# A change to a kernel

A Trainium2 kernel in Tile for eight cores. Each change is traced through the code before it is run; then its result is given, and at the end why.

## The inputs

From the reference program:

~~~python
D_MODEL = 1024
BATCH = 1
SEQ = 512
DEPTH = 1
CHUNK = 64
Q_BLOCK = 128
FOX_HEADS = 8
FOX_HEAD_DIM = 64
FOX_WIDTH = FOX_HEADS * FOX_HEAD_DIM
DIFF_HEADS = 4
DIFF_HALF_DIM = 64
DIFF_HEAD_DIM = 2 * DIFF_HALF_DIM
DIFF_WIDTH = DIFF_HEADS * DIFF_HEAD_DIM
MIX_WIDTH = FOX_WIDTH + DIFF_WIDTH
IN_COLS = 3 * FOX_WIDTH + FOX_HEADS + 3 * DIFF_WIDTH
PEER_HEADS = 8
PEER_N_KEYS = 128
PEER_N_EXPERTS = PEER_N_KEYS * PEER_N_KEYS
PEER_HALF_DIM = 128
PEER_QUERY_DIM = 2 * PEER_HALF_DIM
PEER_TOPK = 16
PEER_TOKEN_BLOCK = 128
RMS_EPS = 1e-6
kernel_name = "hybrid_fox_diffattn_peer_block"
_drawn_inputs = setup_float32
def setup_float32(seed: int = 0) -> dict:
    key = jax.random.key(0)
    ks = jax.random.split(key, 17)
    f32 = jnp.float32
    n = lambda k, shape, sc: jax.random.normal(k, shape, f32) * sc
    return {
        "x": n(ks[0], (BATCH, SEQ, D_MODEL), 1.0),
        "norm1_g": 1.0 + n(ks[1], (DEPTH, D_MODEL), 0.02),
        "w_in": n(ks[2], (DEPTH, D_MODEL, IN_COLS), D_MODEL ** -0.5),
        "b_f": 2.5 + n(ks[3], (DEPTH, FOX_HEADS), 0.5),
        "lambda_q1": n(ks[4], (DEPTH, DIFF_HALF_DIM), 0.1),
        "lambda_k1": n(ks[5], (DEPTH, DIFF_HALF_DIM), 0.1),
        "lambda_q2": n(ks[6], (DEPTH, DIFF_HALF_DIM), 0.1),
        "lambda_k2": n(ks[7], (DEPTH, DIFF_HALF_DIM), 0.1),
        "subln_g": 1.0 + n(ks[8], (DEPTH, DIFF_HEAD_DIM), 0.02),
        "w_out": n(ks[9], (DEPTH, MIX_WIDTH, D_MODEL), MIX_WIDTH ** -0.5),
        "norm2_g": 1.0 + n(ks[10], (DEPTH, D_MODEL), 0.02),
        "peer_w_q": n(ks[11], (DEPTH, D_MODEL, PEER_HEADS * PEER_QUERY_DIM), D_MODEL ** -0.5),
        "peer_sub_keys": n(ks[12], (DEPTH, PEER_HEADS, 2, PEER_N_KEYS, PEER_HALF_DIM), PEER_HALF_DIM ** -0.5),
        "peer_u": n(ks[13], (DEPTH, PEER_N_EXPERTS, D_MODEL), D_MODEL ** -0.5),
        "peer_v": n(ks[14], (DEPTH, PEER_N_EXPERTS, D_MODEL), 0.5),
        "final_g": 1.0 + n(ks[15], (D_MODEL,), 0.02),
    }
def setup_float32(seed=0):
    import zlib
    import numpy as np
    out = dict(_drawn_inputs(seed))
    spreads = {}
    factors = {}
    for name, (base, spread) in spreads.items():
        noise = np.random.default_rng([zlib.crc32(name.encode()), seed]).standard_normal(out[name].shape)
        drawn = base * np.exp(spread * noise) if base else spread * noise
        out[name] = __import__('jax').numpy.asarray(drawn.astype(out[name].dtype))
    for name, factor in factors.items():
        out[name] = (out[name] * factor).astype(out[name].dtype)
    return out
def setup_inputs():
    return {k: jnp.asarray(v).astype(jnp.bfloat16) for k, v in setup_float32(0).items()}
~~~

## The kernel

This version passes the check below.

~~~python
from concourse import mybir
import concourse.bass as bass
import ml_dtypes
from contextlib import ExitStack
import numpy as np
ALU = mybir.AluOpType
AF = mybir.ActivationFunctionType
BF = mybir.dt.bfloat16
F32 = mybir.dt.float32
U32 = mybir.dt.uint32
F16 = mybir.dt.float16
EPS = 1e-6
BIG = 3e38
NEG = -1e30
ALL = [list(range(8))]
RECTS = ((0, 1, 16), (1, 2, 8), (2, 4, 5), (4, 8, 3), (8, 16, 1))
NCAND = sum((b - a) * n for a, b, n in RECTS)
def input_shard_spec():
    s = ("core_a", "core_b", "hbm")
    return {
        "b_f": (None, s),
        "w_out": (None, None, s),
        "norm2_g": (None, s),
        "peer_w_q": (None, None, s),
        "peer_sub_keys": (None, s, None, None, None),
        "peer_u": (None, s, None),
        "peer_v": (None, s, None),
    }
def _consts():
    bf = ml_dtypes.bfloat16
    t = np.arange(128)
    tri = np.where(t[None, :] >= t[:, None], -8.0, 0.0).astype(np.float32)
    neg = np.where(np.arange(128)[None, :] > np.arange(128)[:, None], NEG, 0.0).astype(bf)
    u = np.arange(128) % 16
    s = np.arange(128) // 16
    sel = np.zeros((128, 8, 128), np.float32)
    for k in range(8):
        for p in range(128):
            sel[p, k, 16 * k + p % 16] = 1.0
    exp8 = (s[None, :] == np.arange(8)[:, None]).astype(bf)
    dbias = np.zeros((8, 128, 768), np.float32)
    for r in range(8):
        head, par = r // 2, r % 2
        slope = 2.0 ** (-2 * (head + 1))
        for tile, off, n in ((par, 0, 256), (3 - par, 256, 512)):
            q = tile * 128 + np.arange(128)[:, None]
            k = np.arange(n)[None, :]
            b = -8.0 * slope * np.abs(q - k)
            dbias[r, :, off:off + n] = np.where(k // 64 <= q // 64, b, NEG)
    m2 = (u[:, None] == u[None, :]).astype(np.float32) / 1024.0
    cb = np.zeros((128, 384), bf)
    cb[:, 0:128] = np.eye(128)
    cb[:, 128:256] = neg
    cb[0:8, 256:384] = exp8
    return dict(cb=cb, tri=tri, m2=m2, sel=sel.astype(bf), dbias=dbias)
def kernel(tc, ins, outs):
    with tc.manual_schedule():
        _kernel(tc, ins, outs)
def _kernel(tc, ins, outs):
    nc = tc.nc
    V, S, T, P = nc.vector, nc.scalar, nc.tensor, nc.gpsimd
    dram = {k: nc.inline_tensor(v, name="c_" + k) for k, v in _consts().items()}
    X = mybir.AxisListType.X
    stack = ExitStack()
    block = {}
    def open_exchanges(dsts):
        stack.close()
        block["cc"] = stack.enter_context(tc.collective(replica_groups=ALL, shared_outs=dsts, sems=len(dsts)))
        block["n"] = 0
    def exchange(dst, src, pat, rearrange=False, **kw):
        cc = block["cc"]
        sem = cc.sems[block["n"]]
        block["n"] += 1
        kw["rearrange" if rearrange else "repeat"] = pat
        inc = cc.remote_dma_broadcast_einops(dst, src, remote_sem=sem, **kw)
        cc.wait_inc(sem, inc, acquire=[dst])
    AG = "R p f -> S p R f"
    with tc.sbuf_pool(name="sb", bufs=1) as sb, tc.psum_pool(name="ps", bufs=1) as ps:
        cnt = [0]
        def bank(tag="a", bufs=4, shape=(128, 512), dt=F32):
            cnt[0] += 1
            return ps.tile(list(shape), dt, name=f"ps{cnt[0]}", tag=tag, bufs=bufs)
        def f2(name, shape=(128, 512), dt=F32):
            cnt[0] += 1
            return sb.tile(list(shape), dt, name=f"{name}_{cnt[0]}", tag="f2", bufs=8)
        def big(name, shape=(128, 8, 512)):
            return sb.tile(list(shape), BF, name=name, tag="t8", bufs=4)
        def small(name, n, dt=F32, bufs=4):
            cnt[0] += 1
            return sb.tile([128, n], dt, name=f"{name}_{cnt[0]}", tag=name, bufs=bufs)
        xT = big("xT")
        cb = sb.tile([128, 384], BF, name="cb")
        S.dma_start(cb[:], dram["cb"][:, :])
        S.dma_start(xT[:], ins["x"][0], transpose=True)
        S.preload_act_table_set("natural_log_exp_and_others")
        rows = sb.tile([8, 128], BF, name="rows")
        P.dma_start(rows[:], ins["norm1_g"][0].rearrange("(k p) -> k p", p=128))
        pid = nc.sync.partition_id()
        warm = sb.tile([128, 512], BF, name="warm")
        V.memset(warm[:], 0.0)
        ones = sb.tile([128, 128], BF, name="ones")
        V.memset(ones[:], 1.0)
        mean1024 = sb.tile([128, 128], BF, name="mean1024")
        V.memset(mean1024[:], 1.0 / 1024)
        mean128 = sb.tile([128, 128], BF, name="mean128")
        V.memset(mean128[:], 1.0 / 128)
        warm_bank = ["g", 2]
        def keep_warm(n):
            junk = bank(*warm_bank)
            for _ in range(n):
                T.matmul(junk[:], lhsT=ones[:], rhs=warm[:], start=True, stop=True)
        pt_ = T.partition_id()
        sp0 = (pt_ % 2) * 128
        sp1 = 384 - (pt_ % 2) * 128
        keep_warm(4)
        ident, neg, exp8 = cb[:, 0:128], cb[:, 128:256], cb[0:8, 256:384]
        bfc = sb.tile([128, 1], BF, name="bfc")
        P.dma_start(bfc[:], ins["b_f"][0:1, :].to_broadcast([128, 1]))
        lamr = sb.tile([128, 4, 64], BF, name="lamr")
        for i, k in enumerate(("lambda_q1", "lambda_k1", "lambda_q2", "lambda_k2")):
            P.dma_start(lamr[:, i, :], ins[k][0:1, :].to_broadcast([128, 64]))
        rows2 = sb.tile([2, 128], BF, name="rows2")
        P.dma_start(rows2[0:1, :], ins["norm2_g"][0:1, :])
        P.dma_start(rows2[1:2, :], ins["subln_g"][0:1, :])
        fg8 = sb.tile([8, 128], BF, name="fg8")
        P.dma_start(fg8[:], ins["final_g"].rearrange("(k p) -> k p", p=128))
        W = sb.tile([128, 8, 577], BF, name="W", tag="w9", bufs=2)
        w = ins["w_in"][0]
        tri = sb.tile([128, 128], F32, name="tri")
        dmask = sb.tile([128, 768], F32, name="dmask", tag="eq", bufs=1)
        def load_w(*parts):
            for o, src, n in parts:
                nc.sync.dma_start(W[:, :, o:o + n], w[:, bass.ds(src, n)].rearrange("(k p) c -> p k c", p=128))
        load_w((576, pid + 1536, 1), (0, pid * 64, 64), (64, pid * 64 + 512, 64), (256, (pid // 2) * 128 + 2056, 128))
        nc.sync.dma_start(tri[:], dram["tri"][:, :])
        load_w((128, (pid // 2) * 128 + 1544, 128), (384, pid * 64 + 1024, 64), (448, (pid // 2) * 128 + 2568, 128))
        nc.sync.dma_start(dmask[:], dram["dbias"][bass.ds(pid, 1)].rearrange("a p f -> (a p) f"))
        wof = sb.tile([128, 8, 128], BF, name="wof")
        for t in range(2):
            nc.sync.dma_start(wof[t * 64:(t + 1) * 64], ins["w_out"][0][0:512, :].rearrange("(h p) c -> p h c", p=64))
        wod = sb.tile([128, 4, 128], BF, name="wod")
        nc.sync.dma_start(wod[:], ins["w_out"][0][512:1024, :].rearrange("(h p) c -> p h c", p=128))
        skT = sb.tile([128, 256], BF, name="skT")
        nc.sync.dma_start(skT[:], ins["peer_sub_keys"][0, 0].rearrange("a k c -> (a k) c"), transpose=True)
        UT = [sb.tile([128, 8, 512], BF, name=f"UT{r}", tag="uv", bufs=5) for r in range(4)]
        def load_u(r, a=0, b=512):
            nc.sync.dma_start(UT[r][:, :, a:b], ins["peer_u"][0][r * 512 + a:r * 512 + b, :], transpose=True)
        load_u(0)
        load_u(1, 0, 128)
        wq = sb.tile([128, 8, 256], BF, name="wq")
        def load_wq():
            V.memset(wq[:, :, 0:1], 0.0)
            nc.sync.dma_start(wq[:], ins["peer_w_q"][0].rearrange("(k p) c -> p k c", p=128))
        sel = sb.tile([128, 8, 128], BF, name="sel")
        m2 = sb.tile([128, 128], F32, name="m2")
        Vt = [sb.tile([128, 4, 1024], BF, name=f"Vt{r}", tag="uv", bufs=5) for r in range(4)]
        def load_v(r, tiles=range(4)):
            if r < 3:
                V.memset(Vt[r][:, tiles[0], 0:1], 0.0)
            for j in tiles:
                i = r * 4 + j
                nc.sync.dma_start(Vt[r][:, j, :], ins["peer_v"][0][i * 128:(i + 1) * 128, :])
            if r == 1:
                nc.sync.dma_start(sel[:], dram["sel"][:, :, :])
                nc.sync.dma_start(m2[:], dram["m2"][:, :])
        onef = sb.tile([128, 128], F32, name="onef")
        V.memset(onef[:], 1.0)
        vv = sb.tile([128, 4, 256], BF, name="vv")
        V.memset(vv[:, :, 0:64], 1.0)
        epst = sb.tile([128, 1], F32, name="epst")
        V.memset(epst[:], EPS)
        pv = V.partition_id()
        def rstd_of(out, mean_square):
            S.activation(out, mean_square, AF.Ln, bias=epst[0:out.shape[0], :])
            S.activation(out, out, AF.Exp, scale=-0.5)
        pt = bank("s", 2)
        T.matmul(pt[:, 0:8], lhsT=rows[:], rhs=ident[0:8, 0:8], start=True, stop=True)
        keep_warm(13)
        gcol = sb.tile([128, 10], F32, name="gcol")
        V.tensor_copy(gcol[:, 0:8], pt[:, 0:8])
        sq = big("sq")
        rbp = bank("s", 2)
        rb = f2("rb")
        xg = big("xg")
        def gain(k):
            V.tensor_scalar(xg[:, k, :], xT[:, k, :], gcol[:, k:k + 1], None, ALU.mult)
        def square(k, eng):
            if eng is S:
                S.activation(sq[:, k, :], xT[:, k, :], AF.Square)
            else:
                eng.tensor_tensor(sq[:, k, :], xT[:, k, :], xT[:, k, :], ALU.mult)
        for k in range(8):
            gain(k)
        for k in (6, 7):
            square(k, P)
        for k in range(8):
            if k < 4:
                square(k, S)
            elif k < 6:
                square(k, V)
        iotj = sb.tile([128, 128, 16], BF, name="iotj")
        P.iota(iotj[:], [[1, 128], [0, 16]], base=0, channel_multiplier=0, allow_small_or_imprecise_dtypes=True)
        iotc = sb.tile([128, NCAND, 16], BF, name="iotc")
        P.iota(iotc[:], [[1, NCAND], [0, 16]], base=0, channel_multiplier=0, allow_small_or_imprecise_dtypes=True)
        identf = sb.tile([128, 128], F32, name="identf")
        V.tensor_copy(identf[:], ident)
        ident16 = sb.tile([128, 128], F16, name="ident16")
        V.tensor_copy(ident16[:], ident)
        pqk = bank()
        pf = bank("g", 2)
        T.matmul(pf[:, 0:12], lhsT=ones[:], rhs=warm[:, 0:12], start=True, stop=False, skip_group_check=True)
        def forget(ks):
            for k in ks:
                for tt in range(4):
                    T.matmul(pf[:, tt:tt + 1], lhsT=xg[:, k, tt * 128:(tt + 1) * 128], rhs=W[:, k, 576:577], start=False,
                             stop=(k == 7), skip_group_check=True)
        def qk(ks):
            for k in ks:
                T.matmul(pqk[:], lhsT=W[:, k, 0:128], rhs=xg[:, k, :], start=(k == 0), stop=(k == 7))
        def sums(ks):
            for k in ks:
                for tt in range(4):
                    T.matmul(pf[:, 8 + tt:9 + tt], lhsT=sq[:, k, tt * 128:(tt + 1) * 128], rhs=mean1024[:, 0:1], start=False,
                             stop=(k == 5), skip_group_check=True)
        forget((0, 1))
        sums((0,))
        forget((2, 3))
        sums((1,))
        forget((4, 5))
        sums((6, 2))
        forget((6, 7))
        qk(range(1))
        sums((3, 7, 4, 5))
        rc = sb.tile([128, 4], F32, name="rc")
        rstd_of(rc[:], pf[:, 8:12])
        scratch = sb.tile([128, 2304], F32, name="scratch", tag="w9", bufs=2)
        gate, cpr = scratch[:, 0:512], scratch[:, 512:1024]
        zf = sb.tile([128, 4], F32, name="zf")
        V.tensor_tensor(zf[:], pf[:, 0:4], rc[:], ALU.mult)
        V.tensor_scalar(zf[:], zf[:], bfc[:, 0:1], None, ALU.add)
        az = sb.tile([128, 4], F32, name="az")
        V.scalar_tensor_tensor(az[:], zf[:], -1.0, zf[:], ALU.mult, ALU.max)
        S.activation(az[:], az[:], AF.Exp, scale=-1.0)
        S.activation(az[:], az[:], AF.Ln, bias=1.0)
        dgr = scratch[:, 1280:1792].rearrange("p (a f) -> p a f", a=4)
        dgh = dgr.bitcast(BF).rearrange("p a (c f) -> p a c f", c=2)
        for t in range(4):
            V.tensor_scalar(dgh[:, t, 0, :], identf[:], rc[:, t:t + 1], None, ALU.mult)
        for t in range(4):
            V.scalar_tensor_tensor(dgh[:, t, 1, :], identf[:], rc[:, t:t + 1], dgh[:, t, 0, :], ALU.mult, ALU.subtract)
        def project_in(p, o, ks=range(8)):
            for k in ks:
                T.matmul(p[:], lhsT=W[:, k, o:o + 128], rhs=xg[:, k, :], start=(k == 0), stop=(k == 7))
        qk(range(1, 8))
        pdk, pdq = bank(), bank()
        project_in(pdk, 256, range(4))
        for t in range(4):
            for c in range(2):
                T.matmul(rbp[:, t * 128:(t + 1) * 128], lhsT=ones[:], rhs=dgh[:, t, c, :], start=(c == 0), stop=(c == 1))
        S.activation(rb[:], rbp[:], AF.Copy)
        project_in(pdk, 256, range(4, 8))
        qT = sb.tile([64, 512], BF, name="qT")
        kT = sb.tile([64, 512], BF, name="kT")
        sgcol = sb.tile([128, 1], F32, name="sgcol")
        lamt = sb.tile([128, 1], F32, name="lamt")
        lam = lamt[:, 0:1]
        lj = scratch[:, 1024:1152].rearrange("p (a b) -> p a b", a=2)
        l2 = sb.tile([128, 2], F32, name="l2")
        for i in range(2):
            P.tensor_tensor(lj[:, i, :], lamr[:, 2 * i, :], lamr[:, 2 * i + 1, :], ALU.mult)
        V.tensor_reduce(l2[:], lj, X, ALU.add)
        for t, o in enumerate((sp0, sp1)):
            for k in range(8):
                T.matmul(pdq[:, t * 128:(t + 1) * 128], lhsT=W[:, k, 128:256], rhs=xg[:, k, bass.ds(o, 128)], start=(k == 0), stop=(k == 7))
        pt2 = bank("g", 2)
        T.matmul(pt2[:, 0:2], lhsT=rows2[:], rhs=ident[0:2, 0:2], start=True, stop=True)
        lf = sb.tile([128, 8], F32, name="lf")
        V.scalar_tensor_tensor(lf[:, 0:4], zf[:], 0.0, az[:], ALU.min, ALU.subtract)
        V.tensor_scalar(lf[:, 5:6], lf[:, 0:1], -8.0, None, ALU.mult)
        for i in (1, 2):
            V.scalar_tensor_tensor(lf[:, 5 + i:6 + i], lf[:, i:i + 1], -8.0, lf[:, 4 + i:5 + i], ALU.mult, ALU.add)
        for tt in range(4):
            sl = slice(tt * 128, (tt + 1) * 128)
            if tt % 2:
                S.activation(cpr[:, sl], tri[:], AF.Identity, scale=lf[:, tt:tt + 1], bias=lf[:, 4 + tt:5 + tt])
            else:
                V.tensor_scalar(cpr[:, sl], tri[:], lf[:, tt:tt + 1], lf[:, 4 + tt:5 + tt] if tt else 0.0, ALU.mult, ALU.add)
        V.tensor_tensor(qT[:], pqk[0:64, :], rb[0:64, :], ALU.mult)
        V.tensor_tensor(kT[:], pqk[64:128, :], rb[64:128, :], ALU.mult)
        kd = sb.tile([128, 512], BF, name="kd")
        V.tensor_tensor(kd[:], pdk[:], rb[:], ALU.mult)
        qd = sb.tile([128, 2, 128], BF, name="qd")
        sl0 = (pv % 2) * 128
        sl1 = 384 - (pv % 2) * 128
        V.tensor_tensor(qd[:, 0, :], pdq[:, 0:128], rb[:, bass.ds(sl0, 128)], ALU.mult)
        V.tensor_tensor(qd[:, 1, :], pdq[:, 128:256], rb[:, bass.ds(sl1, 128)], ALU.mult)
        V.tensor_copy(gcol[:, 8:10], pt2[:, 0:2])
        V.tensor_scalar(sgcol[:], gcol[:, 9:10], 1.0 - 0.2, None, ALU.mult)
        S.activation(l2[:], l2[:], AF.Exp)
        nb2 = {"a": 4, "s": 2, "g": 2}
        fsp, fes, dsp, dps, dfs, dgs_, tps, pvs = {}, {}, {}, {}, {}, {}, {}, {}
        pT0 = sb.tile([128, 3, 128], BF, name="pT0", tag="Gs", bufs=2)
        pT1 = sb.tile([128, 4, 2, 128], BF, name="pT1", tag="Gs", bufs=2)
        def val(tt, tag):
            pvs[tt] = bank(tag, nb2[tag])
            for k in range(8):
                T.matmul(pvs[tt][:, 0:192], lhsT=xg[:, k, tt * 128:(tt + 1) * 128], rhs=W[:, k, 384:576], start=(k == 0), stop=(k == 7))
        def val_out(tt):
            S.activation(vv[:, tt, 64:256], pvs[tt][:, 0:192], AF.Copy, scale=rc[:, tt:tt + 1])
        def fox_scores(tt, tag):
            n = (tt + 1) * 128
            fsp[tt] = sp = bank(tag, nb2[tag])
            T.matmul(sp[:, 0:n], lhsT=qT[:, tt * 128:n], rhs=kT[:, 0:n], start=True, stop=False, skip_group_check=True)
            T.matmul(sp[:, tt * 128:n], lhsT=ident, rhs=neg, start=False, stop=True, skip_group_check=True)
        def diff_scores(s_, n, tag):
            for c in range(2):
                dsp[s_, c] = bank(tag, nb2[tag])
                T.matmul(dsp[s_, c][:, 0:n], lhsT=qd[c * 64:(c + 1) * 64, s_, :], rhs=kd[c * 64:(c + 1) * 64, 0:n], start=True, stop=True)
        def fox_max(tt):
            n = (tt + 1) * 128
            e = f2(f"ef{tt}")
            st = small("st", 4, bufs=8)
            V.tensor_tensor_reduce(out=e[:, 0:n], in0=fsp[tt][:, 0:n], in1=gate[:, 0:n], scale=-0.125, scalar=BIG, op0=ALU.add, op1=ALU.min,
                                   accum_out=st[:, 0:1])
            fes[tt] = e, st
        def fox_exp(tt):
            n = (tt + 1) * 128
            e, st = fes[tt]
            fes[tt] = pb = small("pb", 512, BF, 4)
            S.activation(pb[:, 0:n], e[:, 0:n], AF.Exp, scale=-1.0, bias=st[:, 0:1])
        def diff_max(s_, c, n, off):
            e = f2(f"ed{s_}{c}")
            st = small("st", 4, bufs=8)
            V.tensor_tensor_reduce(out=e[:, 0:n], in0=dsp[s_, c][:, 0:n], in1=dmask[:, off:off + n], scale=-0.125, scalar=BIG,
                                   op0=ALU.add, op1=ALU.min, accum_out=st[:, 0:1])
            dfs[s_, c] = e, st
        def diff_exp(s_, c, n):
            e, st = dfs[s_, c]
            dps[s_, c] = p = f2(f"pd{s_}{c}", (128, 512), F16)
            S.activation(p[:, 0:n], e[:, 0:n], AF.Exp, scale=-1.0, bias=st[:, 0:1], accum_out=st[:, 1:2])
        def diff_scale(s_):
            for c in range(2):
                st = dfs[s_, c][1]
                V.reciprocal(st[:, 2:3], st[:, 1:2])
                dgs_[s_, c] = d = small("dg16", 128, F16, 4)
                if c:
                    V.tensor_tensor(st[:, 2:3], st[:, 2:3], lam, ALU.mult)
                V.tensor_scalar(d[:], ident16[:], st[:, 2:3], None, ALU.mult)
        def fox_transpose(tt, tp, o):
            for kb in range(tt + 1):
                T.transpose(tp[:, o + kb, :], fes[tt][:, kb * 128:(kb + 1) * 128], ident)
        exs = [sb.tile([128, 256], BF, name=f"exs{h}") for h in range(2)]
        exg = [sb.tile([128, 8, 256], BF, name=f"exg{h}", tag="Gr", bufs=4) for h in range(2)]
        ops, pds, ods, rsds, osqs = {}, {}, {}, {}, {}
        def fox_av(h, tag):
            ops[h] = op = bank(tag, nb2[tag])
            if h == 0:
                T.matmul(op[:, 0:256], lhsT=vv[:, 0, 0:128], rhs=pT0[:, 0:2, :], start=True, stop=False, skip_group_check=True)
                T.matmul(op[:, 128:256], lhsT=vv[:, 1, 0:128], rhs=pT0[:, 2, :], start=False, stop=True, skip_group_check=True)
            else:
                for kb in range(4):
                    lo = 0 if kb < 3 else 1
                    T.matmul(op[:, lo * 128:256], lhsT=vv[:, kb, 0:128], rhs=pT1[:, kb, lo:2, :], start=(kb == 0), stop=(kb == 3),
                             skip_group_check=True)
        def fox_inv(h):
            op = ops[h]
            oz = sb.tile([128, 256], F32, name=f"oz{h}", tag="oz", bufs=1)
            S.activation(oz[64:128, 0:256], op[0:64, 0:256], AF.Ln)
            S.activation(oz[64:128, 0:256], oz[64:128, 0:256], AF.Exp, scale=-1.0)
            ops[h] = op, oz
        def fox_norm(h):
            op, oz = ops[h]
            for t in range(2):
                sl = slice(t * 128, (t + 1) * 128)
                V.tensor_tensor(exs[h][t * 64:(t + 1) * 64, 0:128], op[64:128, sl], oz[64:128, sl], ALU.mult)
        def diff_transpose(s_, n, tag):
            tps[s_] = tp = bank(tag, nb2[tag], (128, 4, 128))
            for kb in range(n // 128):
                for c in range(2):
                    T.matmul(tp[:, kb, :], lhsT=dps[s_, c][:, kb * 128:(kb + 1) * 128], rhs=dgs_[s_, c][:], start=(c == 0), stop=(c == 1))
        def diff_out(s_, n):
            nb = n // 128
            pds[s_] = pd = sb.tile([128, 4, 128], BF, name=f"pd{s_}", tag="pd", bufs=2)
            V.tensor_copy(pd[:, 0:nb, :], tps[s_][:, 0:nb, :])
        def diff_av(s_, n, tag):
            nb = n // 128
            ods[s_] = od = bank(tag, nb2[tag])
            for kb in range(nb):
                T.matmul(od[:, 0:128], lhsT=vv[:, kb, 128:256], rhs=pds[s_][:, kb, :], start=(kb == 0), stop=(kb == nb - 1))
        def diff_square(s_, tag):
            osq = sb.tile([128, 128], BF, name=f"osq{s_}")
            S.activation(osq[:], ods[s_][:, 0:128], AF.Square)
            osqs[s_] = ssp = bank(tag, nb2[tag])
            T.matmul(ssp[:, 0:128], lhsT=mean128[:], rhs=osq[:], start=True, stop=True)
        def diff_rstd(s_):
            rsds[s_] = rsd = sb.tile([128, 128], F32, name=f"rsd{s_}")
            rstd_of(rsd[:], osqs[s_][:, 0:128])
        def diff_norm(s_):
            V.scalar_tensor_tensor(exs[s_][:, 128:256], ods[s_][:, 0:128], sgcol[:, 0:1], rsds[s_][:], ALU.mult, ALU.mult)
        hs, hts = f2("hs"), f2("hts")
        hgx = [sb.tile([128, 260], BF, name=f"hgx{h}") for h in range(2)]
        hgT = big("hgT", (128, 2, 8, 260))
        hnT = big("hnT")
        rs2 = sb.tile([128, 4], F32, name="rs2")
        rc2 = sb.tile([128, 4], F32, name="rc2")
        qhi = sb.tile([128, 2, 2, 256], BF, name="qhi")
        qlo = sb.tile([128, 2, 2, 256], BF, name="qlo")
        def project(h):
            hl = slice(h * 256, (h + 1) * 256)
            hp = [bank(), bank()]
            for r in range(8):
                for t in range(2):
                    T.matmul(hp[t][:, 0:128], lhsT=wof[t * 64:(t + 1) * 64, r, :], rhs=exg[h][t * 64:(t + 1) * 64, r, 0:128],
                             start=(r == 0), stop=False)
            for t in range(2):
                for r in range(8):
                    if (r % 2 if h == 0 else 1 - r % 2) == t:
                        T.matmul(hp[t][:, 0:128], lhsT=wod[:, r // 2, :], rhs=exg[h][:, r, 128:256], start=False, stop=(r >= 6))
                tl = slice(h * 256 + t * 128, h * 256 + (t + 1) * 128)
                V.tensor_tensor(hs[:, tl], hp[t][:, 0:128], xT[:, bass.ds(pv, 1), tl].rearrange("p a f -> p (a f)"), ALU.add)
            V.tensor_scalar(hgx[h][:, 0:256], hs[:, hl], gcol[:, 8:9], None, ALU.mult)
            hsq = sb.tile([128, 256], BF, name=f"hsq{h}")
            S.activation(hsq[:], hs[:, hl], AF.Square)
            htp = bank("a")
            for t in range(2):
                T.transpose(htp[:, t * 128:(t + 1) * 128], hs[:, h * 256 + t * 128:h * 256 + (t + 1) * 128], identf[:])
            keep_warm(2)
            S.activation(hts[:, hl], htp[:, 0:256], AF.Copy)
            sp2 = bank("g", 2)
            for t in range(2):
                T.matmul(sp2[:, t:t + 1], lhsT=hsq[:, t * 128:(t + 1) * 128], rhs=mean1024[:, 0:1], start=True, stop=True)
            V.tensor_copy(hgx[h][:, 256:258], sp2[:, 0:2])
            V.tensor_tensor(hgx[h][:, 258:260], sp2[:, 0:2], hgx[h][:, 256:258], ALU.subtract)
            exchange(hgT[:, h], hgx[h][:], AG)
        rbps, qps = {}, {}
        rbs = f2("rbs")
        def renorm_a(h):
            cl = slice(2 * h, 2 * h + 2)
            V.tensor_reduce(rs2[:, cl], hgT[:, h, :, 256:260].rearrange("p r (a c) -> p c r a", a=2), mybir.AxisListType.XY, ALU.add)
            rstd_of(rs2[:, cl], rs2[:, cl])
            dgs = f2("dgs", (128, 2, 2, 128), BF)
            for t in range(2):
                r = rs2[:, 2 * h + t:2 * h + t + 1]
                V.tensor_scalar(dgs[:, t, 0, :], identf[:], r, None, ALU.mult)
                V.scalar_tensor_tensor(dgs[:, t, 1, :], identf[:], r, dgs[:, t, 0, :], ALU.mult, ALU.subtract)
            rbps[h] = dgs
        def queries(h):
            qps[h] = qp = bank("a", 4, (128, 2, 256))
            for p in range(2):
                for k in range(8):
                    T.matmul(qp[:, p, :], lhsT=wq[:, k, p * 128:(p + 1) * 128], rhs=hgT[:, h, k, 0:256], start=(k == 0), stop=(k == 7))
        def rows_out(h):
            hl = slice(h * 256, (h + 1) * 256)
            dgs = rbps[h]
            rbp2 = bank("g", 2)
            for t in range(2):
                for c in range(2):
                    T.matmul(rbp2[:, t * 128:(t + 1) * 128], lhsT=ones[:], rhs=dgs[:, t, c, :], start=(c == 0), stop=(c == 1))
            S.activation(rbs[:, hl], rbp2[:, 0:256], AF.Copy)
            hn = sb.tile([128, 256], BF, name=f"hn{h}")
            V.scalar_tensor_tensor(hn[:], hs[:, hl], gcol[:, 8:9], rbp2[:, 0:256], ALU.mult, ALU.mult)
            exchange(hnT[:, :, hl], hn[:], AG)
        def queries_out(h):
            S.activation(qhi[:, h], qps[h][:], AF.Copy)
            V.tensor_tensor(qlo[:, h], qps[h][:], qhi[:, h], ALU.subtract)
        scs = []
        def scores(pair):
            sc = bank("s", 2, (128, 2, 2, 128))
            scs.append(sc)
            for h in range(2):
                sl = slice(h * 128, (h + 1) * 128)
                for p in range(2):
                    T.matmul(sc[:, h, p, :], lhsT=qhi[:, pair, p, sl], rhs=skT[:, p * 128:(p + 1) * 128], start=True, stop=False)
                    T.matmul(sc[:, h, p, :], lhsT=qlo[:, pair, p, sl], rhs=skT[:, p * 128:(p + 1) * 128], start=False, stop=True)
        st_ = [dict() for _ in range(4)]
        def route_a(qq):
            d = st_[qq]
            sc = scs[qq // 2][:, qq % 2]
            m = sb.tile([128, 2, 16], F32, name=f"m{qq}", tag="m", bufs=2)
            ix = sb.tile([128, 2, 16], U32, name=f"ix{qq}", tag="ix", bufs=2)
            tmp = sb.tile([128, 2, 128], F32, name=f"tm{qq}", tag="tm", bufs=2)
            for p in range(2):
                V.max(m[:, p, 0:8], sc[:, p, :])
            for p in range(2):
                V.match_replace(tmp[:, p, :], m[:, p, 0:8], sc[:, p, :], -BIG)
            for p in range(2):
                V.max_index(ix[:, p, 0:8], m[:, p, 0:8], sc[:, p, :])
            yield
            for p in range(2):
                V.max(m[:, p, 8:16], tmp[:, p, :])
            for p in range(2):
                V.max_index(ix[:, p, 8:16], m[:, p, 8:16], tmp[:, p, :])
            ca = small("ca", NCAND, bufs=2)
            ce = small("ce", NCAND, bufs=2)
            cd = sb.tile([128, 2, 16], F32, name=f"cd{qq}", tag="cd", bufs=2)
            def rects(eng, dst, src):
                o = 0
                for a, b, n in RECTS:
                    eng.tensor_tensor(dst[:, o:o + (b - a) * n].rearrange("p (a n) -> p a n", n=n),
                                      src[:, 0, a:b].unsqueeze(2).to_broadcast([128, b - a, n]),
                                      src[:, 1, 0:n].unsqueeze(1).to_broadcast([128, b - a, n]), ALU.add)
                    o += (b - a) * n
            rects(V, ca, m)
            yield
            tv = small("tv", 16, bufs=2)
            ti = small("ti", 16, U32, 2)
            ca2 = small("ca2", NCAND, bufs=2)
            V.max(tv[:, 0:8], ca[:])
            V.match_replace(ca2[:], tv[:, 0:8], ca[:], -BIG)
            V.max_index(ti[:, 0:8], tv[:, 0:8], ca[:])
            V.max(tv[:, 8:16], ca2[:])
            dd = sb.tile([128, 4, 16], F32, name=f"d{qq}", tag="d", bufs=2)
            V.max_index(ti[:, 8:16], tv[:, 8:16], ca2[:])
            yield
            V.tensor_scalar(cd[:, 0, :], ix[:, 0, :], 128.0, None, ALU.mult)
            V.tensor_copy(cd[:, 1, :], ix[:, 1, :])
            rects(P, ce, cd)
            V.tensor_scalar(dd[:, 0, :], tv[:], tv[:, 0:1], None, ALU.subtract)
            S.activation(dd[:, 1, :], dd[:, 0, :], AF.Tanh, scale=rc2[:, qq:qq + 1])
            tf = small("tf", 16, BF, 2)
            V.tensor_copy(tf[:], ti[:])
            eq = sb.tile([128, NCAND, 16], BF, name=f"eq{qq}", tag="eqb", bufs=1)
            V.tensor_tensor(eq[:], iotc[:], tf[:].unsqueeze(1).to_broadcast([128, NCAND, 16]), ALU.is_equal)
            ep = sb.tile([128, NCAND, 16], F32, name=f"ep{qq}", tag="eq", bufs=1)
            P.tensor_tensor(ep[:], eq[:], ce[:].unsqueeze(2).to_broadcast([128, NCAND, 16]), ALU.mult)
            z = small("z", 2, bufs=2)
            pk = sb.tile([128, 3, 16], BF, name=f"pk{qq}", tag="pk", bufs=2)
            V.tensor_scalar(dd[:, 2, :], dd[:, 1, :], -1.0, 1.0, ALU.mult, ALU.add)
            V.reciprocal(dd[:, 2, :], dd[:, 2, :])
            V.scalar_tensor_tensor(dd[:, 3, :], dd[:, 1, :], 1.0, dd[:, 2, :], ALU.add, ALU.mult, accum_out=z[:, 0:1])
            V.reciprocal(z[:, 1:2], z[:, 0:1])
            V.tensor_scalar(pk[:, 2, :], dd[:, 3, :], z[:, 1:2], None, ALU.mult)
            d.update(ep=ep, pk=pk)
        routes = [route_a(q) for q in range(4)]
        def finish_routes(qq):
            for _ in routes[qq]:
                pass
        def route_b(qq):
            ep, pk = st_[qq]["ep"], st_[qq]["pk"]
            code = small("co", 16, U32, 2)
            with nc.allow_low_precision(reason="one nonzero integer below 2**14 per row"):
                V.tensor_reduce(code[:], ep[:].rearrange("p c k -> p k c"), X, ALU.add)
            ij = sb.tile([128, 2, 16], U32, name=f"ij{qq}", tag="ij", bufs=2)
            V.tensor_scalar(ij[:, 0, :], code[:], 7, None, ALU.logical_shift_right)
            V.tensor_scalar(ij[:, 1, :], code[:], 127, None, ALU.bitwise_and)
            V.tensor_copy(pk[:, 0:2, :], ij[:])
        hid = [big("hid0"), big("hid1")]
        def hidden(i):
            hh = bank()
            for k in range(8):
                T.matmul(hh[:], lhsT=UT[i // 4][:, k, (i % 4) * 128:(i % 4 + 1) * 128], rhs=hnT[:, k, :], start=(k == 0), stop=(k == 7))
            S.activation(hid[i // 8][:, i % 8, :], hh[:], AF.Gelu)
        NRAW = 3
        raw = {}
        def hidden_raw(i, h):
            if h == 0:
                raw[i] = bank()
            for k in range(8):
                T.matmul(raw[i][:, h * 256:(h + 1) * 256], lhsT=UT[i // 4][:, k, (i % 4) * 128:(i % 4 + 1) * 128], rhs=hgT[:, h, k, 0:256],
                         start=(k == 0), stop=(k == 7))
        def hidden_out(i):
            t = f2("hr")
            V.tensor_tensor(t[:], raw[i][:], rbs[:], ALU.mult)
            S.activation(hid[i // 8][:, i % 8, :], t[:], AF.Gelu)
        cp = bank("s", 2)
        T.matmul(cp[:], lhsT=onef[:], rhs=cpr, start=True, stop=True)
        S.activation(gate, cp[:], AF.Copy)
        diff_scores(0, 256, "g")
        diff_max(0, 0, 256, 0)
        diff_exp(0, 0, 256)
        diff_max(0, 1, 256, 0)
        diff_exp(0, 1, 256)
        fox_scores(0, "a")
        fox_scores(1, "a")
        fox_max(0)
        fox_exp(0)
        fox_max(1)
        fox_exp(1)
        diff_scores(1, 512, "a")
        val(0, "s")
        val(1, "s")
        V.scalar_tensor_tensor(lam, l2[:, 1:2], -(0.8 - 0.6), l2[:, 0:1], ALU.add, ALU.subtract)
        diff_scale(0)
        diff_max(1, 0, 512, 256)
        val_out(0)
        val_out(1)
        diff_exp(1, 0, 512)
        tp0 = bank("a", 4, (128, 4, 128), BF)
        diff_transpose(0, 256, "a")
        fox_transpose(0, tp0, 0)
        fox_transpose(1, tp0, 1)
        fox_scores(2, "a")
        fox_scores(3, "s")
        V.tensor_copy(pT0[:], tp0[:, 0:3, :])
        diff_out(0, 256)
        diff_av(0, 256, "g")
        fox_av(0, "g")
        diff_max(1, 1, 512, 256)
        fox_max(2)
        diff_square(0, "s")
        fox_inv(0)
        diff_rstd(0)
        val(2, "a")
        val(3, "a")
        keep_warm(1)
        fox_max(3)
        fox_norm(0)
        diff_norm(0)
        diff_exp(1, 1, 512)
        open_exchanges([exg[0][:], exg[1][:], hgT[:, 0], hgT[:, 1], hnT[:, :, 0:256], hnT[:, :, 256:512]])
        exchange(exg[0][:], exs[0][:], AG)
        fox_exp(2)
        diff_scale(1)
        fox_exp(3)
        val_out(2)
        val_out(3)
        diff_transpose(1, 512, "a")
        tp2 = bank("a", 4, (128, 4, 128), BF)
        fox_transpose(2, tp2, 0)
        tp3 = bank("s", 2, (128, 4, 128), BF)
        fox_transpose(3, tp3, 0)
        keep_warm(1)
        diff_out(1, 512)
        S.activation(pT1[:, 0:3, 0, :], tp2[:, 0:3, :], AF.Copy)
        V.tensor_copy(pT1[:, :, 1, :], tp3[:])
        load_wq()
        diff_av(1, 512, "g")
        fox_av(1, "g")
        diff_square(1, "s")
        fox_inv(1)
        diff_rstd(1)
        fox_norm(1)
        diff_norm(1)
        exchange(exg[1][:], exs[1][:], AG)
        project(0)
        keep_warm(3)
        project(1)
        renorm_a(0)
        V.tensor_scalar(rc2[:, 0:2], rs2[:, 0:2], 0.5, None, ALU.mult)
        queries(0)
        queries_out(0)
        hidden_raw(0, 0)
        rows_out(0)
        load_v(0, range(2))
        hidden_raw(1, 0)
        scores(0)
        renorm_a(1)
        next(routes[0])
        queries(1)
        rows_out(1)
        V.tensor_scalar(rc2[:, 2:4], rs2[:, 2:4], 0.5, None, ALU.mult)
        queries_out(1)
        next(routes[0])
        hidden_raw(0, 1)
        hidden_raw(1, 1)
        hidden_raw(2, 0)
        hidden_raw(2, 1)
        scores(1)
        S.preload_act_table_set("gelu_and_others")
        for i in range(NRAW):
            hidden_out(i)
        load_u(1, 128, 512)
        load_u(2)
        load_u(3)
        def send_routes(qq):
            tp = bank("s" if qq == 3 else "g", 2, (128, 4, 128), BF)
            T.transpose(tp[0:48, 0, :], st_[qq]["pk"][:].rearrange("p a b -> p (a b)"), ident)
            pkT = sb.tile([48, 128], BF, name=f"pkT{qq}", tag="pkT", bufs=2)
            S.activation(pkT[:], tp[0:48, 0, :], AF.Copy)
            own = owns[qq]
            exchange(own[:].rearrange("p a b -> p (a b)"), pkT[:], "R (w k) (S u) -> S (R k) (w u)", True, sizes=dict(u=16, k=16))
            st_[qq]["own"] = own
        def onehots(qq):
            own = st_[qq]["own"]
            def bc(i):
                return own[:, i, :].unsqueeze(1).to_broadcast([128, 128, 16])
            AB = sb.tile([128, 2, 128, 16], BF, name=f"AB{qq}", tag="w9", bufs=2)
            A, B = AB[:, 0], AB[:, 1]
            V.tensor_tensor(A, iotj[:], bc(0), ALU.is_equal)
            V.tensor_tensor(B, iotj[:], bc(1), ALU.is_equal)
            V.tensor_tensor(A, A, bc(2), ALU.mult)
            st_[qq]["AB"] = (A, B)
        def gates(qq, cs):
            A, B = st_[qq]["AB"]
            if 0 in cs:
                st_[qq]["Gs"] = sb.tile([128, 128, 16], BF, name=f"Gs{qq}", tag="Gs", bufs=2)
            Gs = st_[qq]["Gs"]
            for c in cs:
                gp = bank(*(("a", 4) if c % 2 else ("g", 2)), (128, 4, 128))
                for u in range(4):
                    T.matmul(gp[:, u, :], lhsT=B[:, :, c * 4 + u], rhs=A[:, :, c * 4 + u], start=True, stop=True)
                S.activation(Gs[:, :, c * 4:(c + 1) * 4], gp[:].rearrange("p u i -> p i u"), AF.Copy)
            if 3 in cs:
                Gr = Grs[qq]
                exchange(Gr[:], Gs[:].rearrange("p (c i) u -> p c (i u)", c=8), "R p S f -> S p R f", True)
                st_[qq]["Gr"] = Gr
        def gate_hidden(qq, z):
            gv = st_[qq]["Gr"][:].rearrange("p R (i u) -> p i R u", u=16)
            hv = hid[z][:, :, qq * 128:(qq + 1) * 128].rearrange("p i (R u) -> p i R u", R=8)
            V.tensor_tensor(hv, hv, gv[:, z * 8:(z + 1) * 8], ALU.mult)
        def outputs(qq, half, between=None):
            sl = slice(qq * 128, (qq + 1) * 128)
            if half == 0:
                st_[qq]["os"] = f2("os", (128, 1024), BF)
                st_[qq]["rv"] = rvs[qq]
            osb, rv = st_[qq]["os"], st_[qq]["rv"]
            lo = half * 512
            for n in ((256, 128, 128) if qq == 3 and half == 1 else (512,)):
                hl = slice(lo, lo + n)
                ov = bank()
                for i in range(16):
                    if between and i == 3:
                        between()
                    T.matmul(ov[:, 0:n], lhsT=hid[i // 8][:, i % 8, sl], rhs=Vt[i // 4][:, i % 4, hl], start=(i == 0), stop=(i == 15))
                S.activation(osb[:, hl], ov[:, 0:n], AF.Copy)
                if qq == 3:
                    exchange(rv[:, hl], osb[:, hl], "R (S u) d -> S (R u) d", True, sizes=dict(u=16))
                lo += n
            if qq < 3 and half == 1:
                exchange(rv[:].rearrange("p (r d) -> p r d", r=8), osb[:], "R (S u) (s d) -> S (s u) R d", True, sizes=dict(u=16, s=8))
        def finish_a(qq):
            rv = st_[qq]["rv"]
            s2 = small("s2", 2, bufs=2)
            jk = small("jk", 128, BF, 2)
            h2 = small("h2", 128, bufs=2)
            if qq < 3:
                V.tensor_reduce(h2[:], rv[:].rearrange("p (r d) -> p d r", r=8), X, ALU.add)
                V.tensor_tensor(h2[:], h2[:], hown[:, qq, :], ALU.add)
                V.tensor_tensor_reduce(out=jk[:], in0=h2[:], in1=h2[:], scale=1.0, scalar=0.0, op0=ALU.mult, op1=ALU.add, accum_out=s2[:, 0:1])
            else:
                pr = bank("s", 2)
                T.matmul(pr[:, 0:128], lhsT=identf[:], rhs=hown[:, qq, :], start=True, stop=False)
                for s in range(8):
                    if s == 4:
                        finish_b(2)
                    T.matmul(pr[:, 0:128], lhsT=sel[:, s, :], rhs=rv[:, s * 128:(s + 1) * 128], start=False, stop=(s == 7))
                S.activation(jk[:], pr[:, 0:128], AF.Square, accum_out=s2[:, 0:1])
                V.tensor_tensor(h2[:], pr[:, 0:128], fgs[:], ALU.mult)
            st_[qq].update(h2=h2, s2=s2)
        def finish_b(qq):
            sl = slice(qq * 128, (qq + 1) * 128)
            h2, s2 = st_[qq]["h2"], st_[qq]["s2"]
            pm = bank("g" if qq == 3 else "s", 2)
            T.matmul(pm[:, 0:1], lhsT=m2[:], rhs=s2[:, 0:1], start=True, stop=True)
            rstd_of(s2[:, 1:2], pm[:, 0:1])
            y = small("y", 128, BF, 2)
            if qq == 3:
                S.activation(y[:], h2[:], AF.Copy, scale=s2[:, 1:2])
            else:
                V.scalar_tensor_tensor(y[:], h2[:], s2[:, 1:2], fgs[:], ALU.mult, ALU.mult)
            yg = ygs[qq]
            exchange(yg[:], y[:], "R (s u) d -> S (R u) (s d)", sizes=dict(u=16))
            nc.sync.dma_start(outs[0][0][sl, :], yg[:])
        fgp = bank("g", 2)
        T.matmul(fgp[:, 0:128], lhsT=exp8, rhs=fg8[:], start=True, stop=True)
        fgs = sb.tile([128, 128], F32, name="fgs")
        S.activation(fgs[:], fgp[:, 0:128], AF.Copy)
        hown = sb.tile([128, 4, 128], F32, name="hown")
        owns = [sb.tile([128, 3, 16], BF, name=f"own{q}") for q in range(4)]
        Grs = [sb.tile([128, 8, 256], BF, name=f"Gr{q}", tag="Gr", bufs=4) for q in range(4)]
        rvs = [sb.tile([128, 1024], BF, name=f"rv{q}") for q in range(4)]
        ygs = [sb.tile([128, 1024], BF, name=f"yg{q}") for q in range(4)]
        flat = "p a b -> p (a b)"
        def hid_range(a, b):
            for i in range(a, b):
                hidden(i)
        finish_routes(0)
        next(routes[1])
        hid_range(NRAW, 5)
        route_b(0)
        hid_range(5, 6)
        finish_routes(1)
        open_exchanges([hown[:].rearrange(flat), owns[0][:].rearrange(flat), owns[1][:].rearrange(flat), Grs[0][:],
                        owns[2][:].rearrange(flat), Grs[1][:], owns[3][:].rearrange(flat), rvs[0][:], Grs[2][:], rvs[1][:], Grs[3][:],
                        ygs[0][:], rvs[2][:], ygs[1][:], rvs[3][:, 0:512], rvs[3][:, 512:768], ygs[2][:], rvs[3][:, 768:896], rvs[3][:, 896:1024],
                        ygs[3][:]])
        exchange(hown[:].rearrange("p a b -> p (a b)"), hts[:], "R (S u) f -> S (R u) f", True, sizes=dict(u=16))
        send_routes(0)
        next(routes[2])
        hid_range(6, 9)
        route_b(1)
        load_v(0, range(2, 4))
        load_v(1)
        send_routes(1)
        onehots(0)
        load_v(2)
        hid_range(9, 11)
        next(routes[2])
        gates(0, (0, 1))
        finish_routes(2)
        hid_range(11, 12)
        load_v(3)
        gates(0, (2, 3))
        route_b(2)
        onehots(1)
        next(routes[3])
        hid_range(12, 14)
        send_routes(2)
        hid_range(14, 15)
        gates(1, (0, 1))
        hid_range(15, 16)
        gates(1, (2, 3))
        gate_hidden(0, 0)
        onehots(2)
        gate_hidden(0, 1)
        next(routes[3])
        outputs(0, 0)
        gates(2, (0, 1))
        for z in range(2):
            gate_hidden(1, z)
        finish_routes(3)
        S.preload_act_table_set("natural_log_exp_and_others")
        route_b(3)
        outputs(0, 1)
        gates(2, (2, 3))
        outputs(1, 0, lambda: send_routes(3))
        onehots(3)
        for z in range(2):
            gate_hidden(2, z)
        finish_a(0)
        outputs(1, 1)
        gates(3, (0, 1))
        gates(3, (2, 3))
        outputs(2, 0, lambda: finish_b(0))
        for z in range(2):
            gate_hidden(3, z)
        outputs(2, 1)
        finish_a(1)
        outputs(3, 0)
        finish_b(1)
        finish_a(2)
        outputs(3, 1)
        finish_a(3)
        finish_b(3)
        stack.close()
~~~

## The check

Each version is built for the chip and then run in the instruction-level simulator with its race detector on. The run must end, and the outputs must be finite and agree with the reference within bounds. A version can fail by a data race, a semaphore race, a deadlock, NaN or inf, wrong values, a read of memory that it has not written, or a refusal by the build. The simulator fills memory that was never written with NaN and refuses most reads of bytes that still belong to an earlier tile. Tile gives a tile its slot at its first write; tiles of one tag take their slots in the order in which the code first writes them, while other ready work may be reordered; a deadlock over slots is found when the kernel is built.

## Change 1, to the kernel above

~~~diff
--- before.py
+++ after.py
@@ -135,18 +135,18 @@
         nc.sync.dma_start(tri[:], dram["tri"][:, :])
         load_w((128, (pid // 2) * 128 + 1544, 128), (384, pid * 64 + 1024, 64), (448, (pid // 2) * 128 + 2568, 128))
         nc.sync.dma_start(dmask[:], dram["dbias"][bass.ds(pid, 1)].rearrange("a p f -> (a p) f"))
-        wof = sb.tile([128, 8, 128], BF, name="wof")
-        for t in range(2):
-            nc.sync.dma_start(wof[t * 64:(t + 1) * 64], ins["w_out"][0][0:512, :].rearrange("(h p) c -> p h c", p=64))
-        wod = sb.tile([128, 4, 128], BF, name="wod")
-        nc.sync.dma_start(wod[:], ins["w_out"][0][512:1024, :].rearrange("(h p) c -> p h c", p=128))
         skT = sb.tile([128, 256], BF, name="skT")
         nc.sync.dma_start(skT[:], ins["peer_sub_keys"][0, 0].rearrange("a k c -> (a k) c"), transpose=True)
         UT = [sb.tile([128, 8, 512], BF, name=f"UT{r}", tag="uv", bufs=5) for r in range(4)]
         def load_u(r, a=0, b=512):
             nc.sync.dma_start(UT[r][:, :, a:b], ins["peer_u"][0][r * 512 + a:r * 512 + b, :], transpose=True)
         load_u(0)
-        load_u(1, 0, 128)
+        load_u(1, 0, 256)
+        wof = sb.tile([128, 8, 128], BF, name="wof")
+        for t in range(2):
+            nc.sync.dma_start(wof[t * 64:(t + 1) * 64], ins["w_out"][0][0:512, :].rearrange("(h p) c -> p h c", p=64))
+        wod = sb.tile([128, 4, 128], BF, name="wod")
+        nc.sync.dma_start(wod[:], ins["w_out"][0][512:1024, :].rearrange("(h p) c -> p h c", p=128))
         wq = sb.tile([128, 8, 256], BF, name="wq")
         def load_wq():
             V.memset(wq[:, :, 0:1], 0.0)
@@ -419,19 +419,22 @@
                 tl = slice(h * 256 + t * 128, h * 256 + (t + 1) * 128)
                 V.tensor_tensor(hs[:, tl], hp[t][:, 0:128], xT[:, bass.ds(pv, 1), tl].rearrange("p a f -> p (a f)"), ALU.add)
             V.tensor_scalar(hgx[h][:, 0:256], hs[:, hl], gcol[:, 8:9], None, ALU.mult)
+        def project_out(h):
+            hl = slice(h * 256, (h + 1) * 256)
             hsq = sb.tile([128, 256], BF, name=f"hsq{h}")
             S.activation(hsq[:], hs[:, hl], AF.Square)
-            htp = bank("a")
-            for t in range(2):
-                T.transpose(htp[:, t * 128:(t + 1) * 128], hs[:, h * 256 + t * 128:h * 256 + (t + 1) * 128], identf[:])
-            keep_warm(2)
-            S.activation(hts[:, hl], htp[:, 0:256], AF.Copy)
-            sp2 = bank("g", 2)
+            sp2 = bank("s" if h == 0 else "g", 2)
             for t in range(2):
                 T.matmul(sp2[:, t:t + 1], lhsT=hsq[:, t * 128:(t + 1) * 128], rhs=mean1024[:, 0:1], start=True, stop=True)
             V.tensor_copy(hgx[h][:, 256:258], sp2[:, 0:2])
             V.tensor_tensor(hgx[h][:, 258:260], sp2[:, 0:2], hgx[h][:, 256:258], ALU.subtract)
             exchange(hgT[:, h], hgx[h][:], AG)
+        def residual(h):
+            hl = slice(h * 256, (h + 1) * 256)
+            htp = bank("g", 2)
+            for t in range(2):
+                T.transpose(htp[:, t * 128:(t + 1) * 128], hs[:, h * 256 + t * 128:h * 256 + (t + 1) * 128], identf[:])
+            S.activation(hts[:, hl], htp[:, 0:256], AF.Copy)
         rbps, qps = {}, {}
         rbs = f2("rbs")
         def renorm_a(h):
@@ -624,26 +627,31 @@
         S.activation(pT1[:, 0:3, 0, :], tp2[:, 0:3, :], AF.Copy)
         V.tensor_copy(pT1[:, :, 1, :], tp3[:])
         load_wq()
+        project(0)
         diff_av(1, 512, "g")
         fox_av(1, "g")
         diff_square(1, "s")
+        project_out(0)
         fox_inv(1)
         diff_rstd(1)
         fox_norm(1)
         diff_norm(1)
         exchange(exg[1][:], exs[1][:], AG)
-        project(0)
-        keep_warm(3)
-        project(1)
+        residual(0)
+        keep_warm(2)
         renorm_a(0)
         V.tensor_scalar(rc2[:, 0:2], rs2[:, 0:2], 0.5, None, ALU.mult)
         queries(0)
+        project(1)
         queries_out(0)
         hidden_raw(0, 0)
         rows_out(0)
+        project_out(1)
         load_v(0, range(2))
         hidden_raw(1, 0)
+        residual(1)
         scores(0)
+        hidden_raw(2, 0)
         renorm_a(1)
         next(routes[0])
         queries(1)
@@ -653,13 +661,12 @@
         next(routes[0])
         hidden_raw(0, 1)
         hidden_raw(1, 1)
-        hidden_raw(2, 0)
         hidden_raw(2, 1)
         scores(1)
         S.preload_act_table_set("gelu_and_others")
         for i in range(NRAW):
             hidden_out(i)
-        load_u(1, 128, 512)
+        load_u(1, 256, 512)
         load_u(2)
         load_u(3)
         def send_routes(qq):
~~~

### Trace

1. The diff in order, without judgement.
- The `wof` and `wod` tiles and their three SP loads move behind `skT` and the `load_u` calls.
- `load_u(1, 0, 128)` becomes `load_u(1, 0, 256)`, and the later call becomes `load_u(1, 256, 512)`. Both write `UT[1]`, tag `uv`.
- `project` is cut in three. `project` keeps `hp`, `hs` and `hgx[:, 0:256]`. `project_out` holds `hsq`, `sp2` (tag `s` for h=0, else `g`), `hgx[:, 256:260]` and the `hgT` exchange. `residual` holds `htp` (tag `a` becomes `g`) and `hts`.
- `project(0)` moves before `diff_av(1)`, and `project_out(0)` goes before `fox_inv(1)`. `project(1)` moves behind `queries(0)`. `project_out(1)` follows `rows_out(0)`, and `residual(1)` precedes `scores(0)`. `keep_warm` calls change.
- `hidden_raw(2, 0)` moves ahead of `renorm_a(1)`, so raw bank 2 opens earlier.

2. SP loads. Readers of `wof` and `wod` are the matmuls in `project`, which still come after the `dma_start` lines. No line between uses either name. `UT[1]` receives columns 0:256 and then 256:512, which tile all 512. `hidden(4)` reads 0:128 and `hidden(5)` reads 128:256, both after the loads; `hidden(6)` reads 256:384, after `load_u(1, 256, 512)`. First writes in tag `uv` remain UT0, UT1, Vt0, UT2, UT3, Vt1, Vt2, Vt3, because `load_v(0, range(2))` still precedes `load_u(2)`. The early transposes still stand before any exchange, and the later one stands after the last exchange of the first block, as before.

3. Exchange numbering. Does the new order break the pairing of semaphores and destinations? `exchange` takes `cc.sems[block["n"]]` by counting calls. The first block now runs exg0 (0), hgT0 (1), exg1 (2), hnT0 (3), hgT1 (4), hnT1 (5): six calls for six semaphores. The `shared_outs` list has exg1 at place 1. In the second block, the list puts `owns[3]` at place 6, while the code reaches `outputs(0, 1)` with `rvs[0]` before `send_routes(3)`. A place in the list is therefore not tied to a count. Each call passes its own `sem`, `inc` and `acquire=[dst]`, and every core runs the same order, so each semaphore still has one exchange and one wait.

4. Can the cores wait on each other? hgT0 needs `hgx[0]`, which needs exg0 from all cores, sent before any of the moved code. exg1 needs `fox_norm(1)` and `diff_norm(1)`, which use local data. hnT0 needs hgT0 through `renorm_a(0)`. hgT1 needs exg1. No edge runs back from a later exchange to an earlier one, so even a Pool queue that blocks at each wait makes progress.

5. Tag `a`, four banks. First writes from the changed region: val2, val3, tps1, tp2, then hp0 and hp1 of `project(0)`, qp0, hp0 and hp1 of `project(1)`, raw0, raw1, raw2, qp1, hidden(3).
- hp0/hp1 take val2/val3, read by `val_out(2)` and `val_out(3)` earlier.
- qp0 takes tps1, read by `diff_out(1, 512)`. The next hp0 takes tp2, read by the ScalarE copy into `pT1`.
- The next hp1 takes the first hp0, and raw0 the first hp1; both were read by the VectorE adds of `project(0)`.
- raw1 takes the second hp0. Its reader is in `project(1)`, written before `hidden_raw(1, 0)`; the matmuls of `project(1)` precede raw1 on TensorE.
- raw2 takes the second hp1; qp1 takes qp0. The readers are in `project(1)` and `queries_out(0)`.
Three raw banks plus qp1 make exactly four, and hidden(3) takes the bank of qp1, which `queries_out(1)` releases first. Every release is earlier in the code, so no cycle arises.

6. Tag `s`, two banks: osqs0, tp3, osqs1, sp2(0), scores(0), scores(1). osqs1 needs `diff_rstd(0)`. sp2(0) needs the `pT1[:, :, 1, :]` copy from tp3, already issued. scores(0) and scores(1) between them need `diff_rstd(1)` and the VectorE reads of sp2(0). Had sp2(0) been on `g`, it would have met ods1 and ops1 still open there; the `s` tag avoids that.

7. Tag `g`, two banks: junk, ods1, ops1, htp0, junk, rbp2(0), sp2(1), htp1, rbp2(1), fgp. htp0 waits for `fox_norm(1)`, and the junk bank for `diff_norm(1)`; both precede `residual(0)`. rbp2(0) waits for the copy into `hts`. sp2(1) takes the junk bank. htp1 waits for the `rbs` copy and the `hn` multiply in `rows_out(0)`. rbp2(1) waits for the two VectorE reads of sp2(1). All precede their successors.

8. Engine order around `project_out(0)`. ScalarE runs the `osq` square, then the `hsq` square, then the `Ln` of `fox_inv(1)`. `hsq` needs `hs`, hence `project(0)` matmuls, which TensorE runs before `diff_av(1)`. TensorE then runs `ssp`, then sp2. VectorE runs the adds, the copies from sp2, then `fox_norm(1)`. No engine waits on something queued behind it.

9. SBUF tags and values. Tag `f2` first writes are still hs, hts, dgs0, rbs, dgs1: `residual(0)` precedes `renorm_a(0)`. `hgx[h]` is complete in all 260 columns before its exchange, because `project` fills 0:256 and `project_out` fills 256:260. `xT` is last read in `project(1)`, before `hid0` is first written by `hidden_out(0)`; `hnT` can take the slot of `sq`. Both halves of `hts` are written before the `hown` exchange.

10. PSUM bits. `hidden_raw(2, 1)` starts a group in the bank that holds `hidden_raw(2, 0)`. The Trainium skill's page on PSUM says `first_mm` clears bits and not data, and the first half's group has ended. The columns 0:256 and 256:512 are disjoint, so the data stand. The `sp2` pair are single matmuls.

11. Weighing. The riskiest new access is qp1 in tag `a` with three raw banks already open. It is closed by the readers in `queries_out(0)`, which free the fourth bank before `queries(1)`. The swapped exchange order closes through the counter and the per-call `sem`. The forecast is that the version passes, with the remaining doubt on how the collective block treats the changed order.

Verdict before the run: it passes the check (chance of passing: 86 in 100).

### Result

The version passed the check.

## Why change 1 passed

A near version deadlocked:

~~~text
concourse.bass_interp.DeadlockException: Deadlock detected!
Tile ps70_628 (needed by I-629, InstMatmult from kernel.py::428) is waiting for a slot of tag 'g' of pool 'ps' (bufs=2); all of that tag's slots are held by ps67_612, ps68_617.
If the tiles on a line above must be live at the same time, raise bufs= for their tag or give some of them another tag.
Core 0, ins I-630, InstMatmult from kernel.py::428 deadlocked waiting for instruction I-629, InstMatmult from kernel.py::428 to start in instruction I-630
Core 0, ins I-631, InstTensorCopy from kernel.py::429 deadlocked waiting for instruction I-630, InstMatmult from kernel.py::428 to complete in instruction I-631
[cut]
~~~

From that version to this one:

~~~diff
--- before.py
+++ after.py
@@ -424,5 +424,5 @@
             hsq = sb.tile([128, 256], BF, name=f"hsq{h}")
             S.activation(hsq[:], hs[:, hl], AF.Square)
-            sp2 = bank("g", 2)
+            sp2 = bank("s" if h == 0 else "g", 2)
             for t in range(2):
                 T.matmul(sp2[:, t:t + 1], lhsT=hsq[:, t * 128:(t + 1) * 128], rhs=mean1024[:, 0:1], start=True, stop=True)
~~~

The place that could most easily break is `sp2` of `project_out(0)`, now placed between `diff_square(1, "s")` and `fox_inv(1)`. At that point both `g` banks belong to the tiles of `diff_av(1, 512, "g")` and `fox_av(1, "g")`. Their last readers, `fox_norm(1)` and `diff_norm(1)`, run on VectorE, behind `V.tensor_copy(hgx[h][:, 256:258], sp2[:, 0:2])`.

With `bank("g", 2)` the cycle closes: the `sp2` matmul needs a slot, the slot needs `fox_norm(1)` or `diff_norm(1)`, and those stand behind a copy that needs `sp2`. The near version's message shows this: `ps70_628` waits for tag `g`, held by `ps67_612` and `ps68_617`, and an `InstTensorCopy` waits on a matmul. Counting the calls of `bank`, `f2` and `small`, which share the counter `cnt`, makes 67 the `diff_av` tile, 68 the `fox_av` tile, 69 the `diff_square` tile on `s` and 70 `sp2`. The rest of the chain is cut from the message and is likely as above.

`sp2 = bank("s" if h == 0 else "g", 2)` removes the edge. Tag `s` then holds the `tp3` bank, last read by `V.tensor_copy(pT1[:, :, 1, :], tp3[:])`, which is issued earlier. In the starting kernel `project(0)` came after `diff_norm(1)`, so `g` was safe there. The rule, from the code and the message: a tile needs a slot whose last reader does not wait on that tile. The pass is a simulator result; a chip was not run.

The trace in hindsight. The forecast was right. Step 6 decided it: "Had sp2(0) been on `g`, it would have met ods1 and ops1 still open there", which is what the near version's message reports; step 8 gives the VectorE order that makes it a cycle. Step 7's pairing of single tiles with single freed banks ("sp2(1) takes the junk bank") is an assumption about slot choice that the code does not print. The pass settles the doubt in step 11 about the changed exchange order for this check. `cc.wait_inc` by default executes nothing and holds no engine, so step 4 did not need its case of a Pool queue that blocks at each wait.

To carry over. When a block is moved between the writers and the last readers of other PSUM tiles, list which tiles of its tag are open at the new place, and check whether their last readers sit behind the block's own consumers on the same engine.
